# A change to a kernel

A Trainium2 kernel in raw Bass. Each change is traced through the code before it is run; then its result is given, and at the end why.

## The inputs

From the reference program:

~~~python
D_MODEL = 1024
BATCH = 1
SEQ = 128
DEPTH = 1
DEC_BATCH = 1
DEC_SEQ = 1024
PAST_LEN = 256
GRID_W = 64
D_MIX = D_MODEL
POOL_W = D_MIX // 2
POOL_WINDOWS = (2, 4, 8, 16)
N_POOL_GROUPS = 4
POOL_GROUP_DIM = POOL_W // N_POOL_GROUPS
MLSTM_W = D_MIX - POOL_W
MLSTM_HEADS = 4
MLSTM_HEAD_DIM = MLSTM_W // MLSTM_HEADS
QK_CONV_W = 3
CHUNK = 64
D_FF = 2816
N_GATE_COLS = 4 * MLSTM_HEADS
IN_COLS = POOL_W + 4 * MLSTM_W + N_GATE_COLS
ALPHA = (2.0 * DEPTH) ** 0.25
BETA = (8.0 * DEPTH) ** -0.25
LN_EPS = 1e-5
kernel_name = 'hybrid_pool_mlstm_diffusion_step'
_drawn_inputs = setup_inputs
def setup_inputs(seed: int = 0) -> dict:
    key = jax.random.key(seed)
    ks = jax.random.split(key, 26)
    f32 = jnp.float32
    def nrm(k, shape, s):
        return jax.random.normal(k, shape, f32) * s
    H, DH = MLSTM_HEADS, MLSTM_HEAD_DIM
    gate_base = jnp.array([0.0, 3.0, 0.0, 3.0], f32)[None, :, None]
    return {
        'x_prompt': nrm(ks[0], (BATCH, SEQ, D_MODEL), 1.0),
        'x_sample': nrm(ks[1], (DEC_BATCH, DEC_SEQ, D_MODEL), 1.0),
        'c': nrm(ks[2], (DEC_BATCH, D_MODEL), 1.0),
        'state_C': nrm(ks[3], (DEC_BATCH, DEPTH, 2, H, DH, DH), DH ** -0.5),
        'state_n': nrm(ks[4], (DEC_BATCH, DEPTH, 2, H, DH), 0.5),
        'state_m': nrm(ks[5], (DEC_BATCH, DEPTH, 2, H), 1.0),
        'c_ctx': nrm(ks[6], (D_MODEL,), 1.0),
        'w_ada': nrm(ks[7], (DEPTH, D_MODEL, 6 * D_MODEL), D_MODEL ** -0.5),
        'b_ada': nrm(ks[8], (DEPTH, 6 * D_MODEL), 0.02),
        'w_in': nrm(ks[9], (DEPTH, D_MODEL, IN_COLS), D_MODEL ** -0.5),
        'b_gates': (gate_base + nrm(ks[10], (DEPTH, 4, H), 0.5)).reshape(DEPTH, N_GATE_COLS),
        'w_qk_conv': nrm(ks[11], (DEPTH, QK_CONV_W, 2 * MLSTM_W), QK_CONV_W ** -0.5),
        'hn_g': 1.0 + nrm(ks[12], (DEPTH, MLSTM_W), 0.05),
        'w_pool': nrm(ks[13], (DEPTH, N_POOL_GROUPS, POOL_GROUP_DIM, POOL_GROUP_DIM), POOL_GROUP_DIM ** -0.5),
        'pool_scale': 1.0 + nrm(ks[14], (DEPTH, POOL_W), 0.05),
        'w_out': nrm(ks[15], (DEPTH, D_MIX, D_MODEL), BETA * D_MIX ** -0.5),
        'ln1_g': 1.0 + nrm(ks[16], (DEPTH, D_MODEL), 0.05),
        'ln1_b': nrm(ks[17], (DEPTH, D_MODEL), 0.02),
        'w_up': nrm(ks[18], (DEPTH, D_MODEL, 2 * D_FF), D_MODEL ** -0.5),
        'w_dw': nrm(ks[19], (DEPTH, 3, 3, D_FF), 1.0 / 3.0),
        'b_dw': nrm(ks[20], (DEPTH, D_FF), 0.02),
        'w_down': nrm(ks[21], (DEPTH, D_FF, D_MODEL), BETA * D_FF ** -0.5),
        'ln2_g': 1.0 + nrm(ks[22], (DEPTH, D_MODEL), 0.05),
        'ln2_b': nrm(ks[23], (DEPTH, D_MODEL), 0.02),
    }
def setup_inputs(seed=0):
    import zlib
    import numpy as np
    out = dict(_drawn_inputs(seed))
    spreads = {}
    factors = {'state_C': 8.0,
     'state_n': 8.0,
     'state_m': 8.0,
     'hn_g': 8.0,
     'pool_scale': 4.685,
     'ln1_b': 2.748,
     'b_dw': 8.0,
     'ln2_b': 2.913}
    for name, (base, spread) in spreads.items():
        noise = np.random.default_rng([zlib.crc32(name.encode()), seed]).standard_normal(out[name].shape)
        drawn = base * np.exp(spread * noise) if base else spread * noise
        out[name] = __import__('jax').numpy.asarray(drawn.astype(out[name].dtype))
    for name, factor in factors.items():
        out[name] = (out[name] * factor).astype(out[name].dtype)
    return out
~~~

## The kernel

This version passes the check below. Parts that the changes do not touch are left out, as marked.

~~~python
import concourse.bass as bass
from concourse import mybir
import numpy as np
from contextlib import ExitStack
F32 = mybir.dt.float32
F32R = mybir.dt.float32r
ALU = mybir.AluOpType
ACT = mybir.ActivationFunctionType
P = 128
DM = 1024
KT = DM // P
LAT, CTX = 1024, 128
T = LAT + CTX
NT = T // P
LT = NT - 1
GN = 384
NG = T // GN
GT = GN // P
H = 4
# ... lines 20 to 29 left out
NPROJ = 16
N_ACT_TAP = 8
U_LO = 26
U_C = 2 * NPROJ
U_OUT = U_C + 2 * H
# ... lines 35 to 42 left out
TH = T // 2
# ... lines 44 to 51 left out
V_C, V_CC, V_BADA, V_HN, V_PS, V_CONV, V_BDW, V_N, NV = 0, 8, 16, 64, 68, 72, 96, 118, 126
A_SH1, A_SC1, A_G1, A_SH2, A_SC2, A_G2 = (KT * i for i in range(6))
AC = 512
AB = AC // P
KH = KT // 2
ADA1_BLOCKS = (2, 0, 3, 1)
ROW_BLOCKS = (0, 1)
ACC_BLOCKS = (2, 3)
N_LOAD1 = 2 * len(ADA1_BLOCKS)
N_ADA1 = N_LOAD1 - 2
N_ADA2 = 3 * DM // AC
N_ADA3 = DM // AC
# ... lines 64 to 71 left out
    kind, j = tile // H, tile % H
    return (0, 3 * H, H, 2 * H, 4 * H)[kind] * P + j * P
def proj_unit(n):
    return (n % 2, n // 2) if n < 4 else (n // 2, n % 2)
# ... lines 76 to 83 stand in the diff
ADA_COLS = {min(n for n in range(3, 2 * NPROJ) if ada_done(n) >= KT * (j + 1)) + 2: j for j in range(N_ADA2)}
for _n in range(12):
    JOBS[10 + _n] = ("v", _n // 3, _n % 3)
POOL_FIRST = 24
# ... lines 88 to 94 stand in the diff
          w_qk_conv, hn_g, w_pool, pool_scale, w_out, ln1_g, ln1_b, w_up, w_dw, b_dw, w_down,
          ln2_g, ln2_b, inv_count, y_prompt, y_sample, new_C, new_n, new_m, scan_rows, gate_rows, pool_out, x1_rows, u_rows, t_rows):
    with ExitStack() as stack, nc.allow_non_contiguous_dma(reason="normaliser column of the state, stabiliser rows"):
        def sem(name):
            return stack.enter_context(nc.semaphore(name))
        top = [(nc.sbuf_base + 63) // 64 * 64]
        def place(name, shape, at=None, dt=F32):
            size = 4 * int(np.prod(shape[1:]))
            if at is None:
                at = top[0]
                top[0] = (at + size + 31) // 32 * 32
            return nc.alloc_sbuf_tensor_at(name, shape, dt, offset=(at + 31) // 32 * 32)
# ... lines 107 to 111 left out
        colv = place("colv", [P, NV])
# ... lines 113 to 131 left out
        big = 4 * KT * T
        h1hi = place("h1hi", [P, KT, T], M0, F32R)
        h1lo = place("h1lo", [P, KT, T], M0 + big, F32R)
        xT = place("xT", [P, KT, T], M0 + big)
        qk_at = M0 + 2 * big
        qk = place("qk", [P, 2 * H, T], qk_at)
# ... lines 138 to 143 left out
        adaw1 = place("adaw1", [P, ADA1_RING, KH, AC], qk_at)
        xt_at = qk_at + 4 * ADA1_RING * KH * AC
        xt = place("xt", [P, NT, DM], xt_at)
        work_at = hacc_at + 4 * NT * H * P
        work = place("work", [P, 4, T], work_at)
        past_xt = xt_at + 4 * NT * DM
        assert work_at < past_xt
        rowsv = place("rowsv", [P, P], past_xt)
        rowsd = place("rowsd", [P, 2, P], past_xt + 512)
        bgate = place("bgate", [P, NGATE], past_xt + 1536)
# ... lines 154 to 160 stand in the diff
        cs_at = top[0]
        Cs = place("Cs", [P, 2, H, P + 1])
        tok = place("tok", [P, 3, P])
# ... lines 164 to 168 left out
        tmp_at = top[0]
# ... lines 170 to 179 left out
        assert top[0] <= nc.sbuf_usable_end, (top[0], nc.sbuf_usable_end)
        top[0] = tmp_at
        arow = place("arow", [2, 2, AC], tmp_at + 4 * 4 * AC + 8 * AC)
# ... lines 183 to 188 stand in the diff
        gsum = place("gsum", [P, NT, NGATE], hacc_at + 16384 + 1024)
        assert 1024 + 4 * NT * NGATE <= work_at - hacc_at - 16384
        gf, li = place("gf", [P, P], work_at), place("li", [P, P], work_at + 512)
# ... lines 192 to 195 left out
        mixhi = place("mixhi", [P, KT, T], M0, F32R)
        mixlo = place("mixlo", [P, KT, T], M0 + big, F32R)
        h2hi = place("h2hi", [P, KT, T], M0, F32R)
        h2lo = place("h2lo", [P, KT, T], M0 + big, F32R)
        h2f = place("h2f", [P, KT, T], M0 + big)
# ... lines 201 to 207 left out
        tb = place("tb", [P, 2, DM], work_at)
        wo_w = place("wo_w", [P, 4, UC], work_at + 8 * DM, F32R)
# ... lines 210 to 216 left out
        gs = place("gs", [P, 2, T])
# ... lines 218 to 220 left out
        val = place("val", [P, 2, T])
# ... lines 222 to 297 left out
        ps = stack.enter_context(nc.psum_tensor("ps", [P, 8, 512], F32))
# ... lines 299 to 312 left out
        pe_rows, cols_ready, pe_ada, ada_a, ada_b = sem("pe_rows"), sem("cols_ready"), sem("pe_ada"), sem("ada_a"), sem("ada_b")
# ... lines 314 to 319 left out
        rows_out = sem("rows_out")
        tile_out, conv_done, silu_done = sem("tile_out"), sem("conv_done"), sem("silu_done")
        pool_y, pe_v, v_ready, pe_pool, po_ready = sem("pool_y"), sem("pe_v"), sem("v_ready"), sem("pe_pool"), sem("po_ready")
        pohi_ready, polo_ready = sem("pohi_ready"), sem("polo_ready")
        po_out = [sem(f"po_out{r}") for r in range(3)]
        both = range(2)
        dm_in = [[sem(f"dm_in{p}{d}") for d in both] for p in both]
        qa_in = [sem(f"qa_in{d}") for d in both]
        d_exp, d_sel, qa_ready = ([sem(f"{n}{d}") for d in both] for n in ("d_exp", "d_sel", "qa_ready"))
        pe_s, p_ready, pe_kt, kw_ready = ([sem(f"{n}{d}") for d in both] for n in ("pe_s", "p_ready", "pe_kt", "kw_ready"))
        pe_num, num_used, pe_u, u_used = ([sem(f"{n}{d}") for d in both] for n in ("pe_num", "num_used", "pe_u", "u_used"))
# ... lines 331 to 365 left out
        z_added, ZA_0 = ml_ready, NG
# ... lines 367 to 374 left out
        def x_rows(x_s, x_p, t):
            return x_s[0, t * P:(t + 1) * P, :] if t < LT else x_p[0, :, :]
        def who(t):
# ... lines 378 to 383 stand in the diff
            return slice(g * GN, (g + 1) * GN)
        def chunk(t):
            return slice(t * P, (t + 1) * P)
# ... lines 387 to 396 left out
        def lo_ready(n):
            pool_up, dve_down = U_OUT + 1 - U_LO, U_LO + 2 * KT - 1
            if n < U_LO:
                return wlo_dve, n + 1
            if n < U_OUT:
                return wlo_pool, n - U_LO + 1
            if n == U_OUT + 1:
                return wlo_pool, pool_up
            if n < U_UP:
                return wlo_dve, U_LO + max(n - U_OUT, 1)
# ... lines 407 to 507 left out
        def _(sp):
            ada_v = w_ada[0].rearrange("(k p) n -> p k n", p=P)
            def load_ada1(i):
                if i >= ADA1_RING:
                    sp.wait_ge(acc1_ready, 1)
                blk, half = ADA1_BLOCKS[i // 2], i % 2
# ... lines 514 to 547 left out
            sp.dma_start(wpl[:, :, :], w_pool[0].rearrange("g c d -> c g d")).then_inc(wpl_in, 16)
            po_n = 0
            def spill_pool():
                nonlocal po_n
                g, r = po_n // 3, po_n % 3
                sp.wait_ge(pohi_ready, po_n + 1)
                sp.dma_start(pool_out[0, :, g, grp(r)], pohi[:, r, :].bitcast(F32)).then_inc(po_out[r], 16)
                sp.wait_ge(polo_ready, po_n + 1)
                sp.dma_start(pool_out[1, :, g, grp(r)], polo[:, r, :].bitcast(F32)).then_inc(po_out[r], 16)
                po_n += 1
            pairs = 0
            for n in range(2 * NPROJ):
                if n + RAWN < U_OUT:
                    load_proj(n + RAWN)
                while pairs < N_ADA2 * KT // 2 and 2 * (pairs - 1) <= (0, 0, 2, 4, ADA_FIRST)[min(n, 4)] + ada_done(n - 1) - ADA_FIRST:
                    blk, pair = 4 + pairs // 4, pairs % 4
# ... lines 564 to 572 left out
                if n == 12:
                    sp.wait_ge(exps_ready, 1)
                    sp.dma_start(scan_rows[0], nM[:, :]).then_inc(rows_out, 16)
                    sp.dma_start(scan_rows[1], ai[:, :]).then_inc(rows_out, 16)
# ... lines 577 to 595 left out
            sp.wait_ge(rows_out, 32)
            sp.wait_ge(tok_ready, 1)
            sp.wait_ge(pe_ada, N_ADA1 + N_ADA2)
# ... lines 599 to 643 left out
            sp.wait_ge(mixlo_ready, NG)
# ... lines 645 to 723 left out
            def load_u(p, j):
                n = u_index(p, j)
                dst, done = u_raw[:, n % ARING, :], u_in[n % ARING]
                if p == D_U1 and j < ARING:
                    sp.wait_ge(pe_unit, U_DOWN - N_PROD + 1)
                    sp.wait_ge(pe_ada, N_ADA1 + N_ADA2 + 1)
# ... lines 730 to 741 left out
            def load_split(p, j):
# ... lines 743 to 752 left out
                for part, step in zip(w_split(p, j), (0, 1 if p == D_S3 else -1)):
                    sp.dma_start(part.bitcast(F32), t_rows[first + step, P * j:P * (j + 1), :]).then_inc(raw_in[s % RAWN], 16)
# ... lines 755 to 874 left out
        def _(pe):
            mm = nc.tensor.matmul
# ... lines 877 to 886 left out
            def ada1_rows(i):
# ... lines 888 to 890 left out
                for k in range(KH):
                    kk = (i % 2) * KH + k
                    last = mm(ps[0:2, 6, :], colv[:, V_C + kk:V_CC + kk + 1:V_CC - V_C], adaw1[:, i % ADA1_RING, k, :],
                              start=(kk == 0), stop=(kk == KT - 1))
                last.then_inc(pe_ada, 1)
            def ada1_cols(j):
# ... lines 897 to 899 left out
                for b in range(AB):
                    blk = ROW_BLOCKS[j] * AB + b
                    last = nc.tensor.transpose(ps[:, 7, 2 * blk:2 * blk + 2], arow[:, j % 2, b * P:(b + 1) * P],
                                               ident[0:2, 0:2])
                return last
            def acc_cols(bank, col, acc):
                for b in range(AB):
                    for w in both:
                        last = mm(ps[:, bank, col + 2 * b:col + 2 * b + 2], acc[w][:, b * P:(b + 1) * P], pick[:, w, :],
                                  start=(w == 0), stop=(w == 1))
                return last
            def ada1_acc_cols(a):
# ... lines 912 to 914 left out
                acc_cols(7, 2 * ACC_BLOCKS[a] * AB, [(aacc0, aacc)[a][:, w, :] for w in both]).then_inc(pe_ada, 1)
# ... lines 916 to 923 left out
            ada1_rows(3)
            x_transposes(8)
            ada1_acc_cols(0)
# ... lines 927 to 933 stand in the diff
                for tile in range(2):
                    n = 2 * half + tile
                    if k == 0:
                        wait_lo(pe, n)
                    if kk == 0:
                        pe.wait_ge(xT_out, NT)
                    for g in range(NG):
                        for a, b in ((whi, h1hi), (whi, h1lo), (wlo, h1hi)):
                            last = mm(ps[:, 3 * tile + g, 0:GN], a[:, n % 2, k * P:(k + 1) * P], b[:, kk, grp(g)],
                                      start=(kk == 0 and a is whi and b is h1hi), stop=(kk == KT - 1 and a is wlo))
# ... lines 944 to 973 left out
            def gate_transposes():
                pe.wait_ge(graw_ready, NG)
# ... lines 976 to 978 left out
            def proj_group(n, bank, g):
                for k in range(KT // 2):
                    kk = (n % 2) * KT // 2 + k
                    for a, b in ((whi, h1hi), (whi, h1lo), (wlo, h1hi)):
                        last = mm(ps[:, bank, 0:GN], a[:, n % 2, k * P:(k + 1) * P], b[:, kk, grp(g)],
                                  start=(kk == 0 and a is whi and b is h1hi), stop=(kk == KT - 1 and a is wlo))
                return last
            jobs_done = {"v": 0}
            def gate_job(kind):
# ... lines 988 to 991 left out
                elif kind == "grow":
                    pe.wait_ge(rows_ready, 1)
                    for j in range(2):
                        last = mm(ps[0:1, 7, j * P:(j + 1) * P], gcol[:, j:j + 1], ident[:, :], start=True, stop=True)
                    last.then_inc(pe_grow, 1)
                elif kind == "mcol":
                    pe.wait_ge(mrow_ready, 1)
                    mm(ps[:, 7, 0:1], mrow[0:1, :], one11[0:1, :], start=True, stop=True).then_inc(pe_mcol, 1)
                elif kind == "tok":
                    pe.wait_ge(exps_ready, 1)
                    for j, src in enumerate((Ac, Wr, enm)):
                        nc.tensor.transpose(ps[:, 7, j * P:(j + 1) * P], src[:, :], ident[:, :])
                    mm(ps[:, 7, 3 * P:4 * P], bc(gcol[:, 4:5], [P, P]), ident[:, :], start=True, stop=True).then_inc(pe_tok, 1)
            def misc_job(job):
                _, h, part = job
# ... lines 1007 to 1010 left out
                for ck in range(4 * part, min(4 * part + 4, NT)):
                    last = nc.tensor.transpose(ps[:, 7, (ck % 4) * P:(ck % 4 + 1) * P], qk[:, h, chunk(ck)], ident[:, :])
                last.then_inc(pe_v, 1)
                jobs_done["v"] += 1
            def pool_job(j):
                g, part = divmod(j, 3)
# ... lines 1017 to 1025 stand in the diff
                wait_lo(pe, n)
                if n % 2 == 0:
                    pe.wait_ge(tile_out, tile - 1)
                for g in range(NG):
# ... lines 1030 to 1036 stand in the diff
                    if g == 0 and POOL_FIRST <= n < POOL_LAST:
                        pool_job(2 * (n - POOL_FIRST))
                if n in JOBS:
                    misc_job(JOBS[n])
                if POOL_FIRST <= n < POOL_LAST:
                    pool_job(2 * (n - POOL_FIRST) + 1)
            def o_unit(n, g):
                if g == 0:
                    wait_lo(pe, n)
                    if n % 2 == 0:
                        pe.wait_ge(tile_out, NPROJ - 1 if n == U_C else NPROJ + (n - U_C) // 2)
                last = proj_group(n, g, g)
                if g == NG - 1:
# ... lines 1050 to 1055 stand in the diff
                    pe.wait_ge(silu_done, 2 * H)
                    pe.wait_ge(tile_out, NPROJ)
                else:
                    pe.wait_ge(p_ready[d], s)
                for h in range(H):
                    last = mm(ps[:, 3 + d, h * P:(h + 1) * P], qk[:, H + h, chunk(ck)], qk[:, h, chunk(ck)],
                              start=True, stop=True)
                last.then_inc(pe_s[d], 1)
            def k_transposes(s, d):
# ... lines 1065 to 1067 left out
                elif s >= 1:
# ... lines 1069 to 1071 left out
                for h in range(H):
                    last = nc.tensor.transpose(ps[:, 5, h * P:(h + 1) * P], qk[:, H + h, chunk(ck)], ident[:, :])
                last.then_inc(pe_kt[d], 1)
            def numerators(s, d):
                ck = scan_chunks(s)[d]
                pe.wait_ge(p_ready[d], s + 1)
                if s < LT:
                    pe.wait_ge(qa_ready[d], s + 1)
                    if s == 0:
                        pe.wait_ge(cs_in, 32)
                        pe.wait_ge(cs_n, 1)
                        pe.wait_ge(po_ready, 12)
                        pe.wait_ge(ada_b, 1)
                    elif s >= 1:
# ... lines 1086 to 1088 left out
                for pair in range(2):
                    if d == 1:
                        pe.wait_ge(num_used[0], 2 * s + pair + 1)
                    for hh in range(2):
                        h = 2 * pair + hh
                        out = ps[:, 6 + pair, hh * (P + 1):(hh + 1) * (P + 1)]
                        last = mm(out, Dm[:, s % 2, d, h, :], v1[:, ck, h, :], start=True, stop=(s == LT))
                        if s < LT:
                            last = mm(out, Qa[:, d, h, :], Cs[:, d, h, :], start=False, stop=True)
                    last.then_inc(pe_num[d], 1)
            def updates(s, d):
# ... lines 1100 to 1105 left out
                for pair in range(2):
                    for hh in range(2):
                        h = 2 * pair + hh
                        last = mm(ps[:, 6 + pair, hh * (P + 1):(hh + 1) * (P + 1)], kw[:, d, h, :], v1[:, ck, h, :],
# ... lines 1110 to 1112 left out
            def h_transposes(ck):
# ... lines 1114 to 1118 left out
                else:
                    pe.wait_ge(u_used[1], 2 * NSTEP - 2)
                for h in range(H):
# ... lines 1122 to 1128 stand in the diff
            scores(0, 0)
            scores(0, 1)
            for s in range(NSTEP):
# ... lines 1132 to 1150 left out
            assert not o_groups
            updates(LT, 1)
            def gate_bcast(w, bank):
                for k in range(KT):
                    last = mm(ps[:, bank + k // 4, (k % 4) * P:(k % 4 + 1) * P], bc(adaT[:, A_G1 + k, w:w + 1], [P, P]),
# ... lines 1156 to 1178 left out
            pe.wait_ge(tile_out, NPROJ + H)
# ... lines 1180 to 1184 left out
            for j in range(2 * KT):
                wait_lo(pe, U_OUT + j)
# ... lines 1187 to 1218 left out
            def first_up(q, g):
                hi_w, lo_w = oslot(q)
                for k in range(KT // 2):
                    kk = (q % 2) * KT // 2 + k
# ... lines 1223 to 1226 left out
            def first_group(part, n):
                g = GRP_ORDER[n]
                pe.wait_ge(h2lo_ready, GT * (n + 1))
                pe.wait_ge(out_used, (((7, 7, 8), (8, 9, 9))[part])[g])
# ... lines 1231 to 1243 left out
            def plain_tile():
                for q in range(4):
# ... lines 1246 to 1250 left out
                    for g in range(NG):
                        for k in range(KT // 2):
                            kk = (q % 2) * KT // 2 + k
# ... lines 1254 to 1294 left out
            def ada3_cols():
# ... lines 1296 to 1299 left out
                last.then_inc(pe_ada, 1)
# ... lines 1301 to 1368 left out
        def _(act):
# ... lines 1370 to 1376 left out
            for src, r in ((c.rearrange("a (r f) -> (a r) f", f=P), V_C),
# ... lines 1378 to 1384 left out
                act.dma_start(rowsv[r:r + src.shape[0], :], src).then_inc(rows_in, 16)
# ... lines 1386 to 1392 left out
            def arow_evac(j):
                act.wait_ge(pe_ada, (2, 5)[j])
                fn(arow[:, j % 2, :], ps[0:2, 6, :], ACT.Copy).then_inc(arow_ready, 1)
            def x_norm(t):
                act.wait_ge(nmr_ready, t + 1)
                fn(xt[:, t, :], xt[:, t, :], ACT.Identity, scale=rstd[:, t % 4, :], bias=nmr[:, t % 4, :]).then_inc(xn_ready, 1)
            def h1_parts(k):
# ... lines 1400 to 1402 left out
                for w, tok_ in ((0, slice(0, LAT)), (1, slice(LAT, T))):
                    last = fn(xT[:, k, tok_], xT[:, k, tok_], ACT.Identity,
                              scale=ada1p[:, 0, k, w:w + 1], bias=adaT[:, A_SH1 + k, w:w + 1])
# ... lines 1406 to 1410 left out
            fn(colv[:, :], ps[:, 7, 0:NV], ACT.Copy).then_inc(cols_ready, 1)
# ... lines 1412 to 1429 left out
            fn(dwc[:, :].rearrange("p (j n) -> p j n", j=2),
               ps[:, 7, P:3 * P].rearrange("p (j n) -> p j n", j=2)[:, :, 0:half], ACT.Copy).then_inc(cols_ready, 1)
            def po_evac(j):
                act.wait_ge(pe_pool, j + 1)
# ... lines 1434 to 1446 stand in the diff
            def pool_tile_out(tile):
                act.wait_ge(pe_unit, tile + 3)
                b0 = 3 * tile
                fn(qk[:, H + tile, :].rearrange("p (g n) -> p g n", g=NG), ps[:, b0:b0 + 3, 0:GN], ACT.Copy
# ... lines 1451 to 1455 left out
            def v_evac(h, part):
                j = 3 * h + part
                act.wait_ge(pe_v, j + 1)
                c0, c1 = 4 * part, min(4 * part + 4, NT)
                fn(v1[:, c0:c1, h, 0:P], ps[:, 7, 0:(c1 - c0) * P].rearrange("p (c n) -> p c n", n=P), ACT.Copy
                   ).then_inc(v_ready, 1)
            for n in range(4, 2 * NPROJ):
# ... lines 1463 to 1465 left out
                if POOL_FIRST < n <= POOL_LAST:
                    po_evac(2 * (n - POOL_FIRST) - 1)
                if POOL_FIRST <= n < POOL_LAST:
                    po_evac(2 * (n - POOL_FIRST))
                if n == 5:
                    act.wait_ge(f_abs, 1)
                    link(fn(Wr[:, :], lf[:, :], ACT.Exp, scale=-1.0))
                    fn(Wr[:, :], Wr[:, :], ACT.Ln, bias=1.0).then_inc(ln_ready, 1)
                hi(n + 2)
                if n % 2:
                    tile = n // 2
                    act.wait_ge(pe_unit, n + 1)
                    if tile < H:
                        dst = qk[:, H + tile, :]
                    elif tile < 2 * H:
                        dst = qk[:, tile - H, :]
# ... lines 1482 to 1487 left out
                    if 0 <= j < N_ACT_TAP:
                        if j < H:
                            act.wait_ge(pe_v, 3 * (j + 1))
                        else:
                            act.wait_ge(pe_pool, 3 * (j - H + 1))
# ... lines 1493 to 1500 stand in the diff
                    fn(enm[:, :], enm[:, :], ACT.Exp)
                    fn(gcol[:, 4:5], gcol[:, 4:5], ACT.Exp)
                    fn(Wr[:, :], Ac[:, :], ACT.Exp, bias=gcol[:, 5:6]).then_inc(exps_ready, 1)
            silu(2 * H - 2)
            silu(2 * H - 1)
# ... lines 1506 to 1515 left out
            def kw_make(s, d):
# ... lines 1517 to 1520 left out
                for h in range(H):
                    r = row0(d, ck) + NT * h
                    last = fn(kw[:, d, h, :], ps[:, 5, h * P:(h + 1) * P], ACT.Copy, scale=tok[:, 1, r:r + 1])
                last.then_inc(kw_ready[d], 1)
            fin, normed = [0], [0]
            def h_norm():
                ck, b = final[normed[0]][1], normed[0] % 2
                act.wait_ge(h_shifted, normed[0] + 1)
                for h in range(H):
                    last = fn(hacc[:, ck, h, :], hacc[:, ck, h, :], ACT.Identity, scale=rsh[:, b, h, :], bias=nmh[:, b, h, :])
# ... lines 1531 to 1538 left out
            def out_hi(j):
                raw_wait(act, U_OUT + j)
# ... lines 1541 to 1548 left out
                if j >= 14:
                    act.wait_ge(ml_ready, NG)
                fn(oslot(j)[0], raw[:, j % RAWN, :], ACT.Copy).then_inc(whi_ready, 1)
            def mix_hi(n):
                g = GRP_ORDER[n]
                act.wait_ge(ml_ready, n + 1)
                fn(mixhi[:, H:2 * H, grp(g)], qk[:, 0:H, grp(g)], ACT.Copy).then_inc(mixhi_ready, 1)
            def sigmoid(n):
                g = GRP_ORDER[n]
                fn(work[:, :, grp(g)], work[:, :, grp(g)], ACT.Sigmoid).then_inc(sig_ready, 1)
# ... lines 1559 to 1563 left out
            for s in range(NSTEP):
                if s in O_TILE:
                    act.wait_ge(pe_unit, U_C + 2 * O_TILE[s] + 2)
                    fn(work[:, O_TILE[s], :].rearrange("p (g n) -> p g n", g=NG), ps[:, 0:3, 0:GN], ACT.Copy).then_inc(tile_out, 1)
# ... lines 1568 to 1582 left out
                for i, _ in enumerate(done):
                    h_evac()
                    if s == LT and i == 0:
                        act.wait_ge(tile_out, NPROJ + H)
# ... lines 1587 to 1614 left out
            def modulate2(t):
                act.wait_ge(pe_yT, t + 1)
                w, tok_ = who(TOK_ORDER[t]), chunk(TOK_ORDER[t])
                for k in range(KT):
                    last = fn(h2f[:, k, tok_], ps[:, 6 + k // 4, (k % 4) * P:(k % 4 + 1) * P], ACT.Identity,
                              scale=ada1p[:, 1, k, w:w + 1], bias=adaT[:, A_SH2 + k, w:w + 1])
# ... lines 1621 to 1626 left out
            for t in range(2, NT):
                if t == NT - 2:
                    for q in range(4):
                        raw_wait(act, U_UP + q)
                        act.wait_ge(pe_unit, U_OUT + q + 1)
# ... lines 1632 to 1644 left out
            def acc_init(i, par):
# ... lines 1646 to 1648 left out
                fn(acc_lat, gs[:, par, 0:LAT], ACT.Copy, scale=taps[:, 4:5]).then_inc(acc_begun, 1)
# ... lines 1650 to 1763 left out
            fn(wide(gs[:, 0, :]), ps[:, 0:3, 0:GN], ACT.Copy).then_inc(g_out, 1)
# ... lines 1765 to 1769 left out
            fn(wide(val[:, 0, :]), ps[:, 3:6, 0:GN], ACT.Copy).then_inc(val_copied, 1)
# ... lines 1771 to 1776 left out
            fn(wide(gs[:, 1, :]), ps[:, 0:3, 0:GN], ACT.Copy).then_inc(g_out, 1)
# ... lines 1778 to 1782 left out
            fn(wide(val[:, 1, :]), ps[:, 3:6, 0:GN], ACT.Copy).then_inc(val_copied, 1)
# ... lines 1784 to 1833 left out
        def _(pool):
# ... lines 1835 to 1839 left out
            def sub_hi(out, full, hi_part):
                return nc.gpsimd.tensor_tensor(out, full, hi_part.bitcast(F32), ALU.subtract)
# ... lines 1842 to 1848 left out
            sub_hi(wg2[:, :, NGATE:G2], wgr[:, :, :], wg2[:, :, 0:NGATE]).then_inc(wglo_ready, 1)
# ... lines 1850 to 1852 left out
            for g, win in enumerate(WINDOWS):
# ... lines 1854 to 1890 left out
                link(nc.gpsimd.tensor_copy(padded(b)[1][:, 8:8 + CTX], xg[:, LAT:T]))
                a, b = b, a
                for lv in range(1, steps + 1):
# ... lines 1894 to 1896 left out
                    (al, ac), (bl, bctx) = padded(a), padded(b)
                    for dst, src, n_c in ((bl, al, GRID_W + 2 * ext), (bctx, ac, CTX + 2 * ext)):
                        link(tt(dst[..., at:at + n_c], src[..., at - back:at - back + n_c],
                                src[..., at + ahead:at + ahead + n_c], ALU.add))
                    a, b = b, a
                al, ac = padded(a)
# ... lines 1903 to 1907 left out
                link(tt(bctx[:, 8:8 + CTX], ac[:, 8:8 + CTX], invt[:, g, GRID_H + GRID_W:], ALU.mult))
                link(tt(xl, res, xl, ALU.subtract))
                tt(xg[:, LAT:T], bctx[:, 8:8 + CTX], xg[:, LAT:T], ALU.subtract).then_inc(pool_y, 1)
            def po_lo(j):
                g, r = j // 3, j % 3
# ... lines 1913 to 1919 stand in the diff
            def select(s, d):
                pool.wait_ge(d_exp[d], s + 1)
                D = Dm[:, s % 2, d, :, :]
# ... lines 1923 to 1925 left out
                if s < LT:
# ... lines 1927 to 1930 left out
                    tt(Qa[:, d, :, :], Qa[:, d, :, :], qk[:, 0:H, chunk(ck)], ALU.mult).then_inc(qa_ready[d], 1)
            for n in range(POOL_FIRST, 2 * NPROJ):
                if POOL_FIRST < n <= POOL_LAST:
                    po_lo(2 * (n - POOL_FIRST) - 1)
                if POOL_FIRST <= n < POOL_LAST:
                    po_lo(2 * (n - POOL_FIRST))
# ... lines 1937 to 1941 left out
            for s in range(NSTEP):
                if s in O_HI and O_HI[s] != U_OUT:
                    lo(O_HI[s])
                if s == LT - 1:
                    for r in range(3):
                        pool.wait_ge(po_out[r], 32 * 4)
                    pool.wait_ge(pe_unit, U_OUT - 1)
# ... lines 1949 to 1963 left out
            def mix_lo(n):
# ... lines 1965 to 1967 left out
                sub_hi(mixlo[:, H:2 * H, grp(g)], qk[:, 0:H, grp(g)], mixhi[:, H:2 * H, grp(g)]).then_inc(mixlo_ready, 1)
# ... lines 1969 to 1971 left out
            def lo_up(q):
                pool.wait_ge(whi_ready, U_UP + q + 1)
                hi_w, lo_w = oslot(q)
                sub_hi(lo_w, raw[:, q, :], hi_w).then_inc(wlo_pool, 1)
# ... lines 1976 to 1991 left out
            def t_lo(q):
# ... lines 1993 to 1995 left out
                sub_hi(tlo[:, q, :, :], tf[:, q, :, :], thi[:, q, :, :]).then_inc(tlo_pool, 1)
# ... lines 1997 to 2023 left out
            def s_low(b, jj, n):
                pool.wait_ge(whi_ready, s_unit(b, jj, n) + 1)
                hi_w, lo_w = xslot(N_PROD * jj + n)
                sub_hi(lo_w, block_of(jj, n), hi_w).then_inc(wlo_pool, 1)
# ... lines 2028 to 2042 left out
            def t_low(b, n):
                pool.wait_ge(st_step, 12 * b + (SS_0 + 6 * n + 5))
                sub_hi(st_r[:, 1, :], st[:, 1, :], st_r[:, 0, :]).then_inc(st_step, 1)
                pool.wait_ge(st_step, 12 * b + (SS_0 + 6 * n + 6))
                sub_hi(st_r[:, 2, :], st[:, 2, :], st_r[:, 3, :]).then_inc(t_formed, 1)
            def u_lo(j):
                pool.wait_ge(ushi_ready, j + 1)
                hi_u, lo_u = u_split(D_U1, j)
                sub_hi(lo_u, u_source(D_U1, j), hi_u).then_inc(uslo_first, 1)
            def w_lo(j):
                pool.wait_ge(whi_ready, U_DOWN + j + 1)
                hi_w, lo_w = w_split(D_U1, j)
                sub_hi(lo_w, w_source(D_U1, j), hi_w).then_inc(wlo_pool, 1)
            def xw_lo(p, j):
# ... lines 2057 to 2059 left out
                sub_hi(lo_w[:, :], x_part(p, j), hi_w[:, :]).then_inc(xwlo_ready, 1)
# ... lines 2061 to 2097 left out
        def _(dve):
# ... lines 2099 to 2145 left out
            def ada1_acc(a, i):
# ... lines 2147 to 2150 left out
                for w, v0 in enumerate((V_C, V_CC)):
                    src, s_col, out = adaw1[:, n, i % KH, :], colv[:, v0 + i:v0 + i + 1], out2[:, w, :]
# ... lines 2153 to 2177 left out
            dve.wait_ge(pe_ada, N_ADA1)
# ... lines 2179 to 2182 left out
            def graw_evac(g):
                dve.wait_ge(pe_gate, g + 1)
                v.tensor_copy(graw[:, grp(g)], ps[0:G2, 7 - g % 2, 0:GN]).then_inc(graw_ready, 1)
# ... lines 2186 to 2188 left out
            def gate_inputs():
                dve.wait_ge(consts_in, 3 * 16)
                dve.wait_ge(pe_gate, NG + 1)
# ... lines 2192 to 2221 left out
            def gate_chain3():
# ... lines 2223 to 2229 left out
                for d in both:
                    for h in range(H):
                        r = row0(d, 0) + NT * h
                        if d == 0:
                            src, dst = slice(r, r + LT - 1), slice(r + 1, r + LT)
                        else:
                            src, dst = slice(r + LT - 1, r, -1), (slice(r + LT - 2, r - 1, -1) if r else slice(LT - 2, None, -1))
# ... lines 2237 to 2248 left out
            def gate_chain5():
                dve.wait_ge(pe_tok, 1)
                v.tensor_copy(tok[:, 0, :], ps[:, 7, 0:P])
                tsc(tok[:, 1, :], ps[:, 7, P:2 * P], QK_SCALE, None, ALU.mult)
                v.tensor_copy(tok[:, 2, :], ps[:, 7, 2 * P:3 * P])
                v.tensor_copy(decb[:, :], ps[:, 7, 3 * P:4 * P]).then_inc(tok_ready, 1)
                dve.wait_ge(pe_ada, N_ADA1)
                v.memset(v1[:, :, :, P:P + 1], 1.0).then_inc(v_ready, 1)
            def conv(j):
# ... lines 2258 to 2261 left out
                else:
                    dve.wait_ge(pe_pool, 3 * (j - H + 1))
                src, dst = work[:, tile % 2, :], qk[:, j, :]
                w = [colv[:, V_CONV + KT * a + j:V_CONV + KT * a + j + 1] for a in range(3)]
                if j >= N_ACT_TAP:
                    link(tsc(dst, src, w[1], None, ALU.mult))
                for a in (0, 2):
                    for t0, t1 in ((0, LAT), (LAT, T)):
                        o, i_ = (slice(t0 + 1, t1), slice(t0, t1 - 1)) if a == 0 else (slice(t0, t1 - 1), slice(t0 + 1, t1))
                        last = stt(dst[:, o], src[:, i_], w[a], dst[:, o], ALU.mult, ALU.add)
# ... lines 2272 to 2274 left out
            def ada_unit(u):
                blk, kk = divmod(u, KT)
                pair = u // 2
# ... lines 2278 to 2286 stand in the diff
                        last = stt(out, src, s_col, out, ALU.mult, ALU.add)
                if u % 2:
                    last.then_inc(ada_used, 1)
                    dve.wait_ge(ada_used, pair + 1)
# ... lines 2291 to 2307 left out
            ada_unit(6)
            ada_unit(7)
            for n in range(4, 2 * NPROJ):
                if n == 5:
# ... lines 2312 to 2325 stand in the diff
                    conv(n // 2 - 1 - 2 * H)
            dve.wait_ge(pe_ada, N_ADA1 + N_ADA2)
            link(ada_evac(6, A_G1, A_G2))
            tsc(ada1p[:, 1, :, :], adaT[:, A_SC2:A_SC2 + KT, :], 1.0, None, ALU.add).then_inc(ada_b, 1)
            conv(2 * H - 1)
            dve.wait_ge(pool_y, 4)
            v.tensor_copy(Cs[:, :, :, P:P + 1], colv[:, V_N:V_N + 2 * H].rearrange("p (d h n) -> p d h n", d=2, n=1)
# ... lines 2333 to 2342 left out
            def num_evac(s, d):
# ... lines 2344 to 2347 left out
                for pair in range(2):
                    dve.wait_ge(pe_num[d], 2 * s + pair + 1)
                    hs = slice(2 * pair, 2 * pair + 2)
                    acc2 = ps[:, 6 + pair, 0:2 * (P + 1)].rearrange("p (h n) -> p h n", h=2)
# ... lines 2352 to 2357 left out
                    if (ck, pair) not in seen:
                        seen.add((ck, pair))
                        tt(out, acc2[:, :, 0:P], rb, ALU.mult).then_inc(num_used[d], 1)
                        dve.wait_ge(num_used[d], 2 * s + pair + 1)
                    else:
                        tt(tmph[:, hs, :], acc2[:, :, 0:P], rb, ALU.mult).then_inc(num_used[d], 1)
                        dve.wait_ge(num_used[d], 2 * s + pair + 1)
                        link(tt(out, out, tmph[:, hs, :], ALU.add))
            def u_add(s, d):
# ... lines 2367 to 2369 left out
                for pair in range(2):
                    dve.wait_ge(pe_u[d], (2 * s if s < LT else 2 * s - 2) + pair + 1)
# ... lines 2372 to 2388 left out
            def out_lo(j):
                dve.wait_ge(whi_ready, U_OUT + j + 1)
# ... lines 2391 to 2552 left out
            def load_taps(i):
                v.tensor_copy(taps[:, 0:NTAP], dwc[:, :].rearrange("p (t f) -> p t f", f=FT)[:, :, bass.ds(i, 1)])
                v.tensor_copy(taps[:, NTAP:NTAP + 1], colv[:, bass.ds(i + V_BDW, 1)]).then_inc(conv_step, 1)
# ... lines 2556 to 2560 left out
            def ada3(b, jj, blk):
# ... lines 2562 to 2565 left out
                v.tensor_copy(cpair[:, 1:2], colv[:, bass.ds(m + (V_CC + jj - blk * KT), 1)]).then_inc(ada3_step, 1)
# ... lines 2567 to 2609 left out
            for jj in range(N_BODY):
                seven(BODIES - 1, jj)
                if jj == 0:
                    dve.wait_ge(pe_ada, N_ADA1 + N_ADA2 + 1)
                    tt(adaT[:, A_G2:6 * KT, :], ps[:, 0, AUX:AUX + 2 * KT].rearrange("p (b w) -> p b w", w=2),
                       bc(colv[:, V_BADA + A_G2:V_BADA + 6 * KT].unsqueeze(2), [P, KT, 2]), ALU.add).then_inc(ada_b, 1)
# ... lines 2616 to 2665 left out
            def part(i, half):
# ... lines 2667 to 2820 left out
~~~

## The check

Each version is built for the chip and then run in the instruction-level simulator with its race detector on. The run must end, and the outputs must be finite and agree with the reference within bounds. A version can fail by a data race, a semaphore race, a deadlock, NaN or inf, wrong values, a read of memory that it has not written, or a refusal by the build. The simulator fills memory that was never written with NaN and refuses most reads of bytes that still belong to an earlier tile.

## Change 1, to the kernel above

~~~diff
--- before.py
+++ after.py
@@ -76,8 +76,9 @@
 GATE_JOBS = {(4, 2): "gT", (6, 1): "grow", (8, 0): "mcol", (9, 2): "tok"}
 JOBS = {}
 ADA_FIRST = 8
-ADA_UNITS = {4: 2, 6: 2, 7: 1, 8: 1, 9: 2, 10: 1, 11: 1, 12: 1, 13: 1, 14: 1, 15: 1, 16: 1, 17: 1, 18: 1, 19: 1, 21: 1,
-             23: 1, 24: 3, 25: 3, 26: 3, 27: 4, 28: 4, 29: 3}
+ADA_UNITS = {4: 2, 6: 2, 7: 1, 8: 1, 9: 2, 10: 1, 11: 1, 12: 1, 13: 1, 14: 1, 15: 1, 16: 1, 17: 1, 18: 1, 19: 1, 21: 2,
+             23: 2, 24: 3, 25: 3, 26: 3, 27: 3, 28: 3, 29: 3}
+ADA_SIDE = (3, 5)
 def ada_done(n):
     return ADA_FIRST + sum(c for m, c in ADA_UNITS.items() if m <= n)
 assert ada_done(2 * NPROJ) == N_ADA2 * KT
@@ -88,7 +89,7 @@
 POOL_LAST = POOL_FIRST + 6
 TOK_ORDER = (3, 4, 5, 0, 1, 2, 6, 7, 8)
 GRP_ORDER = (1, 0, 2)
-O_SLOTS = {0: "abc", 1: "ac", 2: "ac", 3: "ac", 4: "abc", 5: "abc", 6: "abc", 7: "abc"}
+O_SLOTS = {0: "ac", 1: "ac", 2: "ac", 3: "ac", 4: "abc", 5: "abc", 6: "abc", 7: "abc"}
 O_HI = {0: 34, 1: 35, 3: 36, 4: 37, 5: 38, 6: 39, 7: 40, 8: 41}
 O_TILE = {1: 0, 4: 1, 6: 2, 8: 3}
 def layer(nc, x_prompt, x_sample, c, state_C, state_n, state_m, c_ctx, w_ada, b_ada, w_in, b_gates,
@@ -154,7 +155,7 @@
         graw = place("graw", [G2, T], past_xt + 1600)
         assert past_xt + 1600 + 4 * T <= work_at + 16 * T
         wpl = place("wpl", [P, H, P], work_at + 4 * 2 * T)
-        po = place("po", [P, GN], work_at + 4 * 2 * T + 4 * H * P)
+        po = [place("po0", [P, GN], work_at + 4 * 2 * T + 4 * H * P), place("po1", [P, GN], past_xt + 1600)]
         pohi = place("pohi", [P, 3, GN], hacc_at, F32R)
         polo = place("polo", [P, 3, GN], hacc_at + 4 * 3 * GN, F32R)
         top[0] = work_at + 16 * T
@@ -183,6 +184,7 @@
         aacc = place("aacc", [P, 2, AC], tmp_at)
         top[0] = tmp_at + 4 * 2 * AC
         adaw = place("adaw", [P, 2, 2, AC])
+        aacc_side = place("aacc_side", [P, 2, AC], tmp_at + 4 * 4 * AC + 8 * AC)
         aacc0 = place("aacc0", [P, 2, AC], M0 + 4 * (KT - 1) * T)
         gi = place("gi", [P, P], hacc_at + 16384)
         onesr = place("onesr", [P, P], hacc_at + 16384 + 512)
@@ -378,6 +380,10 @@
             return int(t >= LT)
         def bc(ap, shape):
             return ap.to_broadcast(shape)
+        def ada_sum(blk):
+            return aacc_side if blk in ADA_SIDE else aacc
+        def pool_bank(j):
+            return ps[:, 7, 0:GN] if j % 2 == 0 else ps[:, 6, P:P + GN]
         def times(b):
             return len(range(b, NT, 4))
         def grp(g):
@@ -927,7 +933,7 @@
             ada1_cols(0).then_inc(pe_adaT, 1)
             def ada2_cols(j):
                 pe.wait_ge(ada_used, 4 * (j + 1))
-                acc_cols(6, 2 * (4 + j) * AB, [aacc[:, w, :] for w in both]).then_inc(pe_ada, 1)
+                acc_cols(6, 2 * (4 + j) * AB, [ada_sum(j)[:, w, :] for w in both]).then_inc(pe_ada, 1)
             def first_tiles(half, k):
                 kk = half * KH + k
                 pe.wait_ge(h1lo_ready, kk + 1)
@@ -1017,9 +1023,9 @@
                 pe.wait_ge(v_ready, 13)
                 pe.wait_ge(wpl_in, 16)
                 pe.wait_ge(pool_y, g + 1)
-                if j:
-                    pe.wait_ge(po_ready, j)
-                mm(ps[:, 7, 0:GN], wpl[:, g, :], qk[:, H + g, grp(part)], start=True, stop=True).then_inc(pe_pool, 1)
+                if j >= 2:
+                    pe.wait_ge(po_ready, j - 1)
+                mm(pool_bank(j), wpl[:, g, :], qk[:, H + g, grp(part)], start=True, stop=True).then_inc(pe_pool, 1)
             gate_transposes()
             for n in range(4, 2 * NPROJ):
                 tile, bank = n // 2, 3 * ((n // 2) % 2)
@@ -1030,7 +1036,9 @@
                     last = proj_group(n, bank + g, g)
                     if g == NG - 1:
                         last.then_inc(pe_unit, 1)
-                    if g == 0 and n in ADA_COLS:
+                    if g == 1 and n in ADA_COLS:
+                        if n > POOL_FIRST:
+                            pe.wait_ge(po_ready, min(2 * (n - POOL_FIRST), 12))
                         ada2_cols(ADA_COLS[n])
                     if (n, g) in GATE_JOBS:
                         gate_job(GATE_JOBS[n, g])
@@ -1050,6 +1058,8 @@
                     last.then_inc(pe_unit, 1)
             for g in range(NG):
                 o_unit(U_C, g)
+            o_groups = [(n, g) for n in range(U_C + 1, U_OUT) for g in range(NG)]
+            o_unit(*o_groups.pop(0))
             def scores(s, d):
                 ck = scan_chunks(s)[d]
                 if s == 0:
@@ -1122,7 +1132,6 @@
                     last = nc.tensor.transpose(ps[:, h_bank(ck), h * P:(h + 1) * P], hacc[:, ck, h, :], ident[:, :])
                 last.then_inc(pe_hT, 1)
                 hT[0] += 1
-            o_groups = [(n, g) for n in range(U_C + 1, U_OUT) for g in range(NG)]
             def o_slot(s, name):
                 if name in O_SLOTS.get(s, ""):
                     o_unit(*o_groups.pop(0))
@@ -1434,13 +1443,13 @@
                 g, r = j // 3, j % 3
                 if j == 0:
                     act.wait_ge(pool_y, 4)
-                else:
-                    act.wait_ge(polo_ready, j)
+                elif j >= 2:
+                    act.wait_ge(polo_ready, j - 1)
+                fn(po[j % 2][:, :], pool_bank(j), ACT.Copy, scale=colv[:, V_PS + g:V_PS + g + 1]).then_inc(po_ready, 1)
+                act.wait_ge(po_ready, j + 1)
                 if j >= 3:
                     act.wait_ge(po_out[r], 32 * g)
-                fn(po[:, :], ps[:, 7, 0:GN], ACT.Copy, scale=colv[:, V_PS + g:V_PS + g + 1]).then_inc(po_ready, 1)
-                act.wait_ge(po_ready, j + 1)
-                fn(pohi[:, r, :], po[:, :], ACT.Copy).then_inc(pohi_ready, 1)
+                fn(pohi[:, r, :], po[j % 2][:, :], ACT.Copy).then_inc(pohi_ready, 1)
             def silu(j):
                 act.wait_ge(conv_done, j + 1)
                 fn(qk[:, j, :], qk[:, j, :], ACT.Silu).then_inc(silu_done, 1)
@@ -1493,8 +1502,8 @@
                         fn(qk[:, j, :].rearrange("p (g n) -> p g n", g=NG), ps[:, b0:b0 + 3, 0:GN], ACT.Copy,
                            scale=colv[:, V_CONV + KT + j:V_CONV + KT + j + 1])
                     fn(dst.rearrange("p (g n) -> p g n", g=NG), ps[:, b0:b0 + 3, 0:GN], ACT.Copy).then_inc(tile_out, 1)
-                    if 2 * H < tile < NPROJ - 1:
-                        silu(tile - 2 * H - 1)
+                elif 2 * H < n // 2 - 1 < NPROJ - 1:
+                    silu(n // 2 - 2 - 2 * H)
                 if n == 8:
                     act.wait_ge(exps_in, 1)
                     fn(ai[:, :], nM[:, :], ACT.Exp, bias=gcol[:, 2:3])
@@ -1913,7 +1922,7 @@
                 pool.wait_ge(pohi_ready, j + 1)
                 if j >= 3:
                     pool.wait_ge(po_out[r], 32 * g)
-                sub_hi(polo[:, r, :], po[:, :], pohi[:, r, :]).then_inc(polo_ready, 1)
+                sub_hi(polo[:, r, :], po[j % 2][:, :], pohi[:, r, :]).then_inc(polo_ready, 1)
             def lo(n):
                 pool.wait_ge(whi_ready, n + 1)
                 sub_hi(wlo[:, n % 2, :], raw[:, n % RAWN, :], whi[:, n % 2, :]).then_inc(wlo_pool, 1)
@@ -2278,9 +2287,11 @@
                 if u % 2 == 0:
                     dve.wait_ge(ada_in[pair % 2], 16 * (pair // 2 + 1))
                 if kk == 0:
-                    dve.wait_ge(pe_ada, N_ADA1 + blk)
+                    dve.wait_ge(pe_ada, N_ADA1 + (blk if blk < ADA_SIDE[0] else blk - 1))
+                    if blk == ADA_SIDE[0]:
+                        dve.wait_ge(rows_out, 32)
                 for w, v0 in enumerate((V_C, V_CC)):
-                    src, s_col, out = adaw[:, pair % 2, u % 2, :], colv[:, v0 + kk:v0 + kk + 1], aacc[:, w, :]
+                    src, s_col, out = adaw[:, pair % 2, u % 2, :], colv[:, v0 + kk:v0 + kk + 1], ada_sum(blk)[:, w, :]
                     if kk == 0:
                         last = tsc(out, src, s_col, None, ALU.mult)
                     else:
@@ -2312,14 +2323,14 @@
                     gate_chain1()
                 if n == 7:
                     gate_chain3()
-                if n == 10:
-                    gate_chain5()
                 if n == 5:
                     gate_chain2()
                 if n + 2 < U_LO:
                     lo(n + 2)
                 if n == 8:
                     gate_chain4()
+                if n == 9:
+                    gate_chain5()
                 for unit in range(ada_done(n - 1), ada_done(n)):
                     ada_unit(unit)
                 if n % 2 == 0 and n // 2 > 2 * H:
~~~

### Trace

1. Hunks in order.
- `ADA_UNITS` and `ADA_SIDE`: when the DVE units run.
- `O_SLOTS[0]` drops "b".
- `po` becomes two tiles, the second at `past_xt + 1600`.
- `aacc_side` at `tmp_at + 4*4*AC + 8*AC`.
- `ada_sum` and `pool_bank` (bank 7, or bank 6 columns 128..511).
- `ada2_cols` reads `ada_sum(j)`.
- `pool_job` waits `po_ready` j-1.
- Ada columns move to g == 1 with a `po_ready` wait.
- One o group is popped before `scores`.
- `po_evac` is reordered.
- `silu` moves to even n.
- `po_lo` reads `po[j % 2]`.
- `ada_unit` gets new waits on `pe_ada` and `rows_out`.
- `gate_chain5` moves from n = 10 to n = 9.

2. Unit counts. From 8: n=9 gives 16, 17 gives 24, 19 gives 26, 21 gives 28, 23 gives 30, then 33, 36, 39, 42, 45, 48 at n=24..29. The assert needs 6*8 = 48 and holds. `ADA_COLS` becomes {5:0, 11:1, 19:2, 26:3, 29:4, 31:5}, with distinct keys.

3. Accumulator reuse. Blocks 0, 1, 2 and 4 use `aacc`; blocks 3 and 5 use the side tile.
- Block 4 overwrites block 2 and waits `pe_ada` 6+3, which counts cols 0..2. Right.
- Block 5 overwrites block 3 and waits 6+4, which counts cols 0..3. Right.
- Block 3 waits 6+2, and nothing of the ada sums was in the side tile before.

Does DVE stall for ever? Unit 40 runs at DVE n=27 and needs cols(3) at PE n=26. That needs `ada_used` 16, met by unit 31 at DVE n=24. No cycle by this path.

4. Bytes of `aacc_side`. `adaw` runs from tmp_at+4096 to +12288, and the side tile from +12288 to +16384, exactly `arow`'s range. `arow`'s last reads are `ada1_cols` transposes, which PE issues before the columns that raise `pe_ada` to 8. MATMULs complete in program order, so those reads are over. Gate arrays may also start at +12288, since `top[0]` stands there after `adaw`; their lines are left out. The visible late readers of gate arrays are the tok transposes of `Ac`, `Wr`, `enm`, closed by `dve.wait_ge(pe_tok, 1)` at n=9, and the two DMAs of `nM` and `ai`, closed by `dve.wait_ge(rows_out, 32)` before unit 24 at n=18. SP issues those at n == 12, so the wait can be met. Whether another array there lives longer cannot be seen. Scan loads follow SP's wait on all `pe_ada`, so the side tile is dead by then.

5. Does `po[1]` overlap live bytes? `past_xt` = qk_at + 8192*ADA1_RING + 36864. The ring must protect slots with `acc1_ready` 1 alone, which fits six (loads 6 and 7 overwrite block 2's). If `qk`, `v1` (18576 bytes) and `hacc` follow each other, work_at is about qk_at+73888 and past_xt about work_at+12128. That satisfies the printed assert, whose limit is 12224. Then `po[1]` is about work_at+13728..15264, above `po[0]` (11264..12800) and above the two live work tiles (0..9216). The placing lines are left out, so this is a fit, not a proof. Its former owner `graw` is read by transposes before unit 4. `o` tile 2 enters this area only at s=6.

6. Two-deep pool ring. Job j writes its bank after `po_ready` j-1, so evacuation j-2, the last of that bank, is done. ACT writes `po[j % 2]` after `polo_ready` j-1, so `po_lo(j-2)` has read it; ACT's own `pohi` read of j-2 is complete by the same wait, since `po_lo(j-2)` waited for `pohi_ready` j-1. For j=2 the value is 1, for j=11 it is 10. The `pohi` copy follows `act.wait_ge(po_ready, j + 1)`, and `po_out[r]` 32*g covers slot r for the DMAs, while `polo_ready` j-1 covers `po_lo(j-3)`. Pool waits `pohi_ready` j+1, after which `po` is also complete.

7. Bank 6 is shared by odd jobs and ada columns (32..79 against 128..511, disjoint). The Trainium skill's PSUM page says that two engines on one bank and quadrant collide even at disjoint columns. Can ACT read bank 6 while PE writes ada columns?
- At n=26, jobs 0..4 are issued; the wait is 4, so odd jobs 1 and 3 are evacuated, and job 4 is in bank 7.
- At n=29 the wait is 10 with jobs 0..10 issued; job 10 is in bank 7.
- At n=31 the wait is 12, everything.

The same page says that `first_mm` clears written-bits over the bank. Each w=0/w=1 pair runs adjacently and each pool matmul is a single start/stop, so no open group loses its bits; earlier data stays. DVE's `ada_evac(6, ...)` waits all `pe_ada`, after the `po_ready` 12 wait. `numerators` at s=0 waits `po_ready` 12 and `ada_b`.

8. Deadlock through those waits. PE n=26 needs ACT's `po_evac(3)` at ACT n=26, which needs `pe_unit` 26, met by unit 25. Its `polo_ready` 2 needs `po_lo(1)`. PE n=29 needs `po_evac(9)`, behind ACT n=28 with `silu(4)`, needing `conv(4)` at DVE n=26, which waits `pe_pool` and loads issued by SP n=26. PE n=31 needs `po_evac(11)` at ACT n=30, behind `silu(4)` and a `po_out` wait on job 7. ACT n=29 needs `pe_unit` 30, already met. SP's spill placement is left out; nothing printed makes it depend on unit 31.

9. `silu` on even n: n=20 gives silu(0), n=30 gives silu(5), then 6 and 7 follow the loop, all eight once. The removed odd-n calls also ordered ACT's overwrite of `work[:, tile % 2]` after the conv. Tile 10 at n=21 overwrites conv(0)'s source, and silu(0) at n=20 waits `conv_done` 1. Tile 15 at n=31 needs conv(5); silu(5) at n=30 waits 6. The order survives.

10. `gate_chain5` at n=9. It waits `pe_tok`, made at PE (9, 2) after `exps_ready`; ACT makes that at n=8 from inputs of `gate_chain4` at DVE n=8. Unit 9's low weights come from DVE n=7, and lo(11) is issued before the chain. No cycle. It reads bank 7 sooner than before.

11. The o groups. Seven units times three is 21; one popped first plus 2+2+2+2+12 = 20 makes 21, so `assert not o_groups` holds. The early pop is (33, 0): bank 0, accumulating on (32, 0), after `wait_lo(33)`. hi(33) is ACT n=31 and the pool loop's low part precedes s=0, whose entry is 34. `pe_unit` reaches 34 at (33, 2) in slot "c" of s=0, before ACT's wait at s=1.

12. SP's ada loads. Pair 16 loads when 30 <= ada_done(23) = 30, so n=24, where unit 32 needs it. Pair 20 loads at n=27 for unit 40. Pair 23 loads at n=29. Each is in time.

13. Weighing. No visible fault. The riskiest new access is the odd pool bank beside the ada columns, closed by `pe.wait_ge(po_ready, min(2 * (n - POOL_FIRST), 12))`. Next is `aacc_side` over gate arrays, closed by `rows_out` 32 as far as the lines show. What remains is an overlap in unseen placements. The forecast is that the check passes.

Verdict before the run: it passes the check (chance of passing: 80 in 100).

### Result

The version passed the check. It also gave the right result on a Trainium2 chip.

## Why change 1 passed

A near version failed with a data race:

~~~text
PsumBankConflict: PSUM bank conflict (core 0): Activation READ(ps) and the earlier PE WRITE(ps) both use PSUM bank 6, partitions 0-31, and nothing orders them: the earlier instruction is PE instruction #1197 and engine Activation is only synchronized with PE instructions through #1181.
Prior Instruction I-3033 :  PE Matmult out=[dt.float32@ps_set+3130:[[4096, 128], [1, 2]]] in=[dt.float32@pick_59_set+2:[[4, 128], [1, 2]], dt.float32@aacc_side_110_set+640:[[1024, 128], [1, 128]]] start_tensor_calc=False stop_tensor_calc=True tile_size=(128, 128) tile_position=(0, 0) 
[cut]
~~~

From that version to this one:

~~~diff
--- before.py
+++ after.py
@@ -1037,5 +1037,7 @@
                     if g == NG - 1:
                         last.then_inc(pe_unit, 1)
-                    if g == 0 and n in ADA_COLS:
+                    if g == 1 and n in ADA_COLS:
+                        if n > POOL_FIRST:
+                            pe.wait_ge(po_ready, min(2 * (n - POOL_FIRST), 12))
                         ada2_cols(ADA_COLS[n])
                     if (n, g) in GATE_JOBS:
~~~

The easiest break is PSUM bank 6. `pool_bank` puts odd pool jobs at `ps[:, 6, P:P + GN]`, while `ada2_cols` writes columns 32 to 79 of the same bank. The columns are disjoint, but the skill's PSUM page and the message agree that two engines in one bank and quadrant conflict.

In the near version the column sums ran at `g == 0` with no wait. The message's output offset 3130 is 6*512 + 58, which is block 3, b = 1, w = 1; `ADA_COLS` puts it at n = 26. Job 3, the last of n = 25, had just filled bank 6. Twelve matmuls of `proj_group` and four column matmuls after it make 1181 + 16 = 1197, so #1181 fits job 3. The ACT read is likely the first copy of `po_evac(3)`; the message does not name it. ACT waits only for that matmul.

Here `pe.wait_ge(po_ready, min(2 * (n - POOL_FIRST), 12))` asks for 4, 10 and 12 at n = 26, 29 and 31. By then jobs up to 4, 10 and 11 are issued, and the only job possibly unread is even, in bank 7. The wait is the protection; `g == 1` alone would not order the read of the last odd job, since the pool job issued just before the columns waits only for evacuations that end before it.

The trace in hindsight. Step 7 decided it: it named the ACT read of an odd job beside the ada columns and closed it with the `po_ready` wait, which the near version lacks. The pass settles for the simulator the overlaps left open in steps 4 and 5, which rested on left-out placements: the gate arrays under `aacc_side`, and `po[1]` with a guessed ring of six. It also settles the unseen spill placement of step 8 and the Pool low part of step 11, as to deadlock. The chip run gave a right result, which by itself proves no ordering.

To carry over. When a change moves one engine's output into a PSUM bank that another engine still reads at other columns, check for each write that a wait covers every earlier read of that bank, counting which jobs are issued at that point.
